# A change to a kernel

A Trainium2 kernel in raw Bass. Each change is traced through the code before it is run; then its result is given, and at the end why.

## The inputs

From the reference program:

~~~python
D_MODEL = 1024
BATCH = 1
SEQ = 512
DEPTH = 1
DEC_BATCH = 1
DEC_SEQ = 32
PAST_LEN = 128
CHUNK = 64
SSM_WIDTH = D_MODEL // 2
SSM_GROUP = 16
SSM_GROUPS = SSM_WIDTH // SSM_GROUP
SSM_STATE = 64
DT_MIN = 1e-3
DT_MAX = 1e-1
POOL_WIDTH = D_MODEL // 2
POOL_WINDOWS = (2, 4, 8, 16)
POOL_GROUPS = len(POOL_WINDOWS)
POOL_GROUP_IN = POOL_WIDTH // POOL_GROUPS
POOL_GROUP_OUT = D_MODEL // POOL_GROUPS
POOL_HIST = max(POOL_WINDOWS) - 1
N_BRANCHES = 2
IN_WIDTH = SSM_WIDTH + POOL_WIDTH + N_BRANCHES * D_MODEL
N_EXPERT_GROUPS = 4
EXPERTS_PER_GROUP = 8
N_EXPERTS = N_EXPERT_GROUPS * EXPERTS_PER_GROUP
TOP_K_INNER = 2
D_EXPERT = D_MODEL // 2
EPS = 1e-6
kernel_name = 'hybrid_s5_pool_hmoe_stream_step'
~~~

The reference program's inputs, by name, type and shape:

~~~text
x_prompt: float32 [1, 512, 1024]
x_sample: float32 [1, 32, 1024]
state_ssm_re: float32 [1, 1, 32, 64]
state_ssm_im: float32 [1, 1, 32, 64]
cache_pool: float32 [1, 1, 15, 512]
g_mix: float32 [1, 1024]
w_in: float32 [1, 1024, 3072]
ssm_a_re: float32 [1, 32, 64]
ssm_a_im: float32 [1, 32, 64]
ssm_log_dt: float32 [1, 32]
ssm_b_re: float32 [1, 32, 64, 16]
ssm_b_im: float32 [1, 32, 64, 16]
ssm_c_re: float32 [1, 32, 16, 64]
ssm_c_im: float32 [1, 32, 16, 64]
ssm_d: float32 [1, 32, 16]
w_glu_a: float32 [1, 512, 1024]
w_glu_b: float32 [1, 512, 1024]
pool_w: float32 [1, 4, 128, 256]
pool_scale: float32 [1, 1024]
w_out: float32 [1, 1024, 1024]
g_ffn: float32 [1, 1024]
w_router_group: float32 [1, 1024, 4]
w_router_expert: float32 [1, 1024, 4, 8]
w_exp_gate: float32 [1, 32, 1024, 512]
w_exp_up: float32 [1, 32, 1024, 512]
w_exp_down: float32 [1, 32, 512, 1024]
g_final: float32 [1024]
~~~

## The kernel

This version passes the check below. Parts that the changes do not touch are left out, as marked.

~~~python
from contextlib import ExitStack
import concourse.bass as bass
from concourse import mybir
ALU = mybir.AluOpType
ACT = mybir.ActivationFunctionType
F32 = mybir.dt.float32
I32 = mybir.dt.int32
X = mybir.AxisListType.X
P = 128
D = 1024
SEQ, DEC = 512, 32
NT = SEQ + DEC
# ... lines 13 to 18 left out
KD = D // P
L = 8
NC = NT // L
PC = SEQ // L
G, N, Q = 32, 64, 16
NJ = G // 2
# ... lines 25 to 29 left out
EXTRA = (NT + TILE - 1) // TILE - 1
# ... lines 31 to 34 left out
HALF = NT // 2
SLOT = 4096
UPW = HIST + SEQ + HIST + DEC
SC = NC - PC
HW = NC + 1
O_W = 0
O_CPOW = 3 * SLOT
O_D = O_CPOW + 2 * NJ * 9 * Q
O_F = O_D + 8 * NT
O_XNT = O_F + SLOT
O_SGS = O_XNT + KD * NT
O_XTOK = O_SGS + 8 * NT
O_GB = O_XTOK + TT * D
O_MISC = O_GB + D
O_USQ = O_MISC + 1728
O_V = O_USQ + G * NC
O_UT = O_V + 4 * NT
O_Z = O_UT + 4 * UPW
O_GC = O_Z + 4 * NT
# ... lines 54 to 60 stand in the diff
O_MT = O_XNT
O_PARROWS = O_SGS
O_SNAT = O_RATE = O_XTOK
O_HSH = O_RATE + NJ * PC
O_RTMP = O_HSH + 2 * NJ * HW
O_COS, O_SIN = O_XTOK + 4 * D, O_XTOK + 5 * D
O_UPT = O_UT
O_POOLW = O_USQ
O_GT = O_V
O_WIN = O_D + 5 * NT
O_HISTROWS = O_USQ + D
O_X2T = O_GC
O_XG, O_XGT, O_GU, O_YSB = O_XTOK + SLOT, O_GB, O_GC, O_GC + D
O_H = (O_XNT + SLOT, O_SGS + SLOT)
RING = (0, SLOT, O_D, O_F, O_SGS, O_USQ, O_UT, 2 * SLOT, O_CPOW, O_XNT, O_XTOK)
EARLY = 7
QUARTER = SLOT // 4
NS = len(RING)
NP = NE // 2
M_ID, M_PAR, M_HIST, M_PW, M_A4, M_TMP, M_SS, M_FIN, M_TRI, M_INV, M_MASK, M_EB = (
    0, 128, 228, 288, 576, 640, 1120, 1152, 1280, 1408, 1472, 1504)
# ... lines 82 to 92 stand in the diff
def emptied_by(owner, i):
    return sum(1 for _, o in TASKS[:i + 1] if o == owner)
def encoder_step(nc, a, out):
    ctx = ExitStack()
    with ctx:
        arena = ctx.enter_context(nc.sbuf_tensor("arena", [P, END], F32))
        ps = ctx.enter_context(nc.psum_tensor("ps", [P, 8, 512], F32))
        x2_rows = nc.dram_tensor("x2_rows", (NT, D), F32).ap()
# ... lines 101 to 106 stand in the diff
            return arena[row0:row0 + rows, offset:offset + words]
        def misc(offset, words, rows=P, row0=0):
            return at(O_MISC + offset, words, rows, row0)
        def slot(s):
            return at(s * SLOT, SLOT)
        def pair(i):
            return ps[:, 2 * (i % 4):2 * (i % 4) + 2, :]
        ident, tri = misc(M_ID, 128), misc(M_TRI, 128)
        prm = misc(M_PAR, 100)
        hist_t = misc(M_HIST, 60).rearrange("p (g c) -> p g c", g=4)
        powers = misc(M_PW, 288).rearrange("p (r t j) -> p r t j", r=2, t=9)
        a4 = misc(M_A4, 64).rearrange("p (j o i) -> p j o i", j=NJ, o=2)
        ss, rstd = misc(M_SS, TT), misc(M_SS + 8, TT)
        ss2 = misc(M_SS + 25, TT)
        fin_cols = misc(M_FIN, 64)
        inv = misc(M_INV, 60).rearrange("p (g c) -> p g c", g=4)
        diag16 = misc(M_MASK, 16)
        ones = misc(M_ONES, P)
        x_tok = at(O_XTOK, TT * D).rearrange("p (i d) -> p i d", i=TT)
        g_b = at(O_GB, D)
        xn_t = at(O_XNT, KD * NT).rearrange("p (k t) -> p k t", k=KD)
# ... lines 128 to 134 stand in the diff
        usq = at(O_USQ, G * NC)
        v = at(O_V, 2 * NJ * PC).rearrange("p (r j c) -> p r j c", r=2, j=NJ)
        vs = misc(M_TMP + 96, NJ * 2 * SC).rearrange("p (j r c) -> p j r c", j=NJ, r=2)
        cos_t, sin_t = (at(o, NJ * PC).rearrange("p (j c) -> p j c", j=NJ) for o in (O_COS, O_SIN))
        rate = at(O_RATE, NJ * PC).rearrange("p (j c) -> p j c", j=NJ)
        h_before = at(O_HSH, 2 * NJ * HW).rearrange("p (r j c) -> p r j c", r=2, j=NJ)
        flat_h = at(O_HSH, 2 * NJ * PC).rearrange("p (r j c) -> p r j c", r=2, j=NJ)
# ... lines 142 to 157 stand in the diff
        prod = at(O_PROD, NJ * 144)
        zeros = at(O_Z, D)
        xn_row = [at(O_XROW, D), at(O_XROW + D, D)]
        junk0 = at(O_JUNK0, D)
        scan_tmp = misc(M_TMP, 64).rearrange("p (j o i) -> p j o i", j=NJ, o=2)
        scan_red = misc(M_TMP + 64, 32).rearrange("p (j o) -> p j o", j=NJ)
        sig_b = [at(O_TEMP + n * NT, NT) for n in range(2)]
        t1 = [at(O_TEMP + (2 + n) * NT, NT) for n in range(2)]
        t2 = [at(O_TEMP + (4 + n) * NT, NT) for n in range(2)]
        win = [at(O_WIN + n * UPW, UPW) for n in range(2)]
        fin_rows = at(O_FIN, P, 64)
        hist_rows = at(O_HISTROWS, 2 * 512, HIST)
        w_r = at(O_WR, 8 * 36).rearrange("p (k n) -> p k n", k=KD)
        x2_t = [at(O_X2T + n * D, D).rearrange("p (k t) -> p k t", k=KD) for n in range(2)]
        junk1 = at(O_GB, D)
        ring = [at(o, SLOT) for o in RING]
        xg = at(O_XG, D)
        xg_t = at(O_XGT, D).rearrange("p (k t) -> p k t", k=KD)
# ... lines 176 to 182 left out
        places = [[O_MISC + M_PAR, O_MISC + M_SS], [O_CPOW + SLOT, O_D], [O_UT + SLOT, O_GC],
                  [O_USQ + SLOT, O_UT], [O_D + SLOT, O_F]]
# ... lines 185 to 200 left out
        g_x = at(O_CPOW + SLOT, KD)
        places[1][0] += KD
# ... lines 203 to 210 left out
        chosen, before = [small(NE) for _ in range(2)], small(NE)
# ... lines 212 to 214 left out
        y_row, x_row = small(NE).bitcast(I32), small(NP).bitcast(I32)
        slot_w = small(2, NE)
        counts = small(NE)
        ov_f, ov_entry = small(TT, 2), small(TT, 2, 4)
        ov_row = small(TT, 2).bitcast(I32)
        ov_tab, ov_unused = small(4), small(1)
        ov_y_row, ov_x_row = small(1).bitcast(I32), small(1).bitcast(I32)
        used_f = at(O_MISC + M_PAR, NE * EXTRA)[0:1].rearrange("p (e j) -> p e j", e=NE)
        ov_mul = at(O_MISC + M_PAR, TT * 2 * NE).rearrange("p (i k e) -> p i k e", i=TT, k=2)
        table = at(O_WR, NE * EXTRA + 8)[0:1].bitcast(I32)
        x_in = [sem(f"x_in{i}") for i in range(TT)]
        x_again, hist_out = sem("x_again"), sem("hist_out")
        small_in, b_loaded, c_loaded = sem("small_in"), sem("b_loaded"), sem("c_loaded")
        dt_ready = sem("dt_ready")
        g_in, w_stream, pw_in, wr_in = sem("g_in"), [sem(f"w_stream{n}") for n in range(4)], sem("pool_w_in"), sem("router_w_in")
# ... lines 230 to 235 stand in the diff
        squares, mean_sq, root, xn_ready = sem("squares"), sem("mean_sq"), sem("root"), sem("xn_ready")
        step_dve, step_pool, ss_ready = sem("step_dve"), sem("step_pool"), sem("ss_ready")
        bbd_ready, cpow_ready, s_ready = sem("bbd_ready"), sem("cpow_ready"), sem("s_ready")
        h_ready_y, fin_ready = sem("h_before_ready"), sem("fin_ready")
        halo_ready, z_ready = sem("halo_ready"), sem("z_ready")
        gated, merged = sem("gated"), sem("merged")
        out_done, x2_ready, x2_stored = sem("out_done"), sem("x2_ready"), sem("x2_stored")
        squares2, mean2, root2 = sem("squares2"), sem("mean2"), sem("root2")
        x2_turned, x2t_ready, lg_done = sem("x2_turned"), sem("x2t_ready"), sem("lg_done")
        neg_ready, exp_ready, chosen_ready = sem("neg_ready"), sem("exp_ready"), sem("chosen_ready")
        before_ready = sem("before_ready")
        val_taken = sem("slot_val_taken")
        rank_done, hot_ready, val_ready = sem("rank_done"), sem("slot_hot_ready"), sem("slot_val_ready")
        id_done, val_done, count_done = sem("slot_id_done"), sem("slot_val_done"), sem("count_done")
        rows_ready, slot_w_ready, counts_ready = sem("rows_ready"), sem("slot_w_ready"), sem("counts_ready")
# ... lines 251 to 266 left out
        def psum_waits(eng, name):
            eng.wait_ge(psum_ready, NUM[name] + 1)
# ... lines 269 to 271 left out
        def expert_w(e, kind):
            l = 3 * e + kind
            return ring[l % NS].rearrange("p (k n) -> p k n", k=4 if kind == 2 else KD), w_arr[l % NS], 16 * (l // NS + 1)
# ... lines 275 to 288 left out
        def _(sp):
# ... lines 290 to 296 left out
            stream = [(w_in[0], 8, "u3"), (w_in[2], 8, "gs3"), (w_in[3], 8, "gs7"), (w_in[1], 8, "up3"),
                      (w_in[4], 8, "gp3"), (w_in[5], 8, "gp7"), (glu[0], 4, "ga7"), (glu[1], 4, "gb7"), (w_out[0], 8, None)]
            def stream_in(b):
                src, k, _ = stream[b]
                sp.dma_start(w_slot(b % 3, k), src).then_inc(w_stream[b % 3], 16)
            stream_in(0)
# ... lines 303 to 308 left out
            small_load(dt_rows, a["ssm_log_dt"][0].rearrange("(j g) -> j g", g=2), small_in)
            small_load(par_rows[80:84, :], a["ssm_d"][0].rearrange("(b g) q -> b (g q)", b=4), small_in)
            small_load(par_rows[84:92, :], a["pool_scale"][0].rearrange("(m p) -> m p", p=P), small_in)
            small_load(par_rows[92:100, :], a["g_ffn"][0].rearrange("(k p) -> k p", p=P), small_in)
            small_load(cache_rows, a["cache_pool"][0, 0], small_in)
            for r, name in enumerate(("ssm_c_re", "ssm_c_im")):
                src = a[name][0].rearrange("(h j g) q n -> g h j q n", h=2, g=2)
                dst = c_in.rearrange("p (r h g n) -> p r h g n", r=2, h=2, g=2)
                for hh in range(2):
                    for g in range(2):
                        sp.dma_start(dst[:, r, hh, g, :], src[g, hh]).then_inc(c_loaded, 16)
            stream_in(1)
            for r, name in enumerate(("ssm_b_re", "ssm_b_im")):
                sp.dma_start(b_in[:, r], a[name][0].rearrange("(j g) n q -> (g n) j q", g=2)).then_inc(b_loaded, 16)
            stream_in(2)
# ... lines 324 to 330 stand in the diff
            for n, name in enumerate(("re_p", "im_p", "re_s", "im_s")):
                sp.dma_start(out[name].rearrange("a b (j g) n -> (a b j) (g n)", g=2),
                             fin_rows[16 * n:16 * n + 16, :]).then_inc(outs_done, 16)
            psum_waits(sp, "y3")
            sp.dma_start(pool_w.rearrange("p (g n) -> p g n", g=4),
                         a["pool_w"][0].rearrange("g p n -> p g n")).then_inc(pw_in, 16)
            for i in range(TT):
                sp.dma_start(x_tok[:ROWS[i], i, :], x_rows_in(i)).then_inc(x_again, 16)
            sp.dma_start(at(O_CPOW, SLOT).rearrange("p (k n) -> p k n", k=8), w_out[1]).then_inc(w_stream[3], 16)
            sp.wait_ge(emptied["act"], emptied_by("act", NUM["hist"]))
            for n, name in enumerate(("hist_p", "hist_s")):
                sp.dma_start(out[name][0, 0], hist_rows[:, n * 512:n * 512 + 512]).then_inc(hist_out, 16)
            psum_waits(sp, stream[4][2])
            stream_in(7)
            psum_waits(sp, "gp7")
            stream_in(8)
# ... lines 347 to 349 left out
            psum_waits(sp, "po7")
            sp.wait_ge(emptied["dve"], emptied_by("dve", NUM["po7"]))
# ... lines 352 to 386 left out
            sp.dma_start(x2_end[4][0:DEC], x2_rows[SEQ:NT]).then_inc(x2_back, 16)
# ... lines 388 to 408 left out
        def _(pool):
# ... lines 410 to 414 left out
            step(pool.memset(ident, 0.0))
            pool.affine_select(out=ident, in_=ident, compare_op=ALU.not_equal, fill=1.0, base=0,
# ... lines 417 to 426 left out
                for c in range(HIST):
                    last = pool.memset(inv[:, gi, c:c + 1], 1.0 / min(w, c + 1))
            last.then_inc(consts, 1)
            pool.memset(zeros, 0.0).then_inc(zero_ready, 1)
            pool.memset(bbd, 0.0).then_inc(toep_zero, 1)
            pool.wait_ge(zero_ready, 1)
            pool.dma_start(ov_rows.rearrange("(p n) c -> p (n c)", p=P), zeros[:, 0:NOV * 4 // P]).then_inc(rows_zeroed, 16)
            pool.wait_ge(taps_ready, 4)
            pool.dma_start(kd, k_sb).then_inc(taps_out, 16)
            pool.wait_ge(taps_out, 16)
            psum_waits(pool, "v3")
            pool.memset(toep, 0.0).then_inc(toep_zero, 1)
            pool.wait_ge(toep_zero, 2)
            taps = kd.rearrange("(g q) (b n) -> q b g n", q=Q, b=4)
            for s in range(L):
# ... lines 442 to 448 stand in the diff
            pool.wait_ge(h_ready_y, 2)
            for gi, w in enumerate(WINDOWS):
                pool.wait_ge(emptied["act"], emptied_by("act", NUM[f"up{gi}"]))
                pool.wait_ge(halo_ready, 2)
                src, span, n = up_t[:, gi, :], 1, 0
                while span < w:
                    dst = win[n % 2]
                    step(pool.tensor_tensor(dst[:, 2 * span - 1:UPW], src[:, 2 * span - 1:UPW],
                                            src[:, span - 1:UPW - span], ALU.add))
                    src, span, n = dst, 2 * span, n + 1
                z = z_t[:, gi, :]
                step(pool.tensor_scalar(z[:, 0:SEQ], src[:, HIST:HIST + SEQ], 1.0 / w, None, ALU.mult))
                step(pool.tensor_tensor(z[:, 0:HIST], src[:, HIST:2 * HIST], inv[:, gi, :], ALU.mult))
                step(pool.tensor_scalar(z[:, SEQ:NT], src[:, 2 * HIST + SEQ:UPW], 1.0 / w, None, ALU.mult))
                step(pool.tensor_tensor(z[:, 0:SEQ], z[:, 0:SEQ], up_t[:, gi, HIST:HIST + SEQ], ALU.subtract))
                pool.tensor_tensor(z[:, SEQ:NT], z[:, SEQ:NT], up_t[:, gi, 2 * HIST + SEQ:UPW],
                                   ALU.subtract).then_inc(z_ready, 1)
            pool.wait_ge(z_ready, 4)
            for m in range(8):
                pool.wait_ge(emptied["dve"], emptied_by("dve", NUM[f"ga{m}"]))
                pool.tensor_tensor(t1[m % 2], t1[m % 2], sgs[:, m, :], ALU.mult).then_inc(gated, 1)
                pool.wait_ge(gated, m + 1)
                pool.wait_ge(emptied["dve"], emptied_by("dve", NUM[f"po{m}"]))
                pool.tensor_tensor(m_t[:, m, :], t1[m % 2], t2[m % 2], ALU.add).then_inc(merged, 1)
            pool.wait_ge(emptied["dve"], emptied_by("dve", NUM["po7"]))
# ... lines 474 to 486 left out
            def gather(j):
                pool.indirect_dma_start(
                    out=xg, out_offset=None, in_=x2_rows,
                    in_offset=bass.IndirectOffsetOnAxis(ap=x_row[:, j:j + 1], axis=0),
                    bounds_check=NT - 1, oob_is_err=False).then_inc(xg_in[j % 2], 16)
# ... lines 492 to 496 left out
            for e in range(NE):
# ... lines 498 to 502 left out
                pool.indirect_dma_start(
                    out=y_parts, out_offset=bass.IndirectOffsetOnAxis(ap=y_row[:, e:e + 1], axis=0),
                    in_=y_sb[e % 2], in_offset=None, bounds_check=4 * NT - 1, oob_is_err=False).then_inc(y_stored[e % 2], 16)
# ... lines 506 to 517 left out
            def more(i, n):
# ... lines 519 to 522 left out
                pool.indirect_dma_start(
                    out=xg[0:TILE], out_offset=None, in_=x2_rows,
                    in_offset=bass.IndirectOffsetOnAxis(ap=ov_x_row[0:TILE], axis=0),
                    bounds_check=NT - 1, oob_is_err=False).then_inc(ov_x, 16)
                pool.wait_ge(y_ready, n + NE)
                pool.sem_inc(ov_seen, 1)
                pool.indirect_dma_start(
                    out=y_parts, out_offset=bass.IndirectOffsetOnAxis(ap=ov_y_row, axis=0),
                    in_=y_sb[0], in_offset=None, bounds_check=4 * NT - 1, oob_is_err=False).then_inc(ov_y, 16)
# ... lines 532 to 537 left out
        def _(act):
            def load(dst, src, s):
                act.dma_start(dst, src).then_inc(s, 16)
            def emptying(ins):
                ins.then_inc(emptied["act"], 1)
# ... lines 543 to 555 left out
            def turned_in(i):
                psum_waits(act, f"xt{i}")
                r = ROWS[i]
                src = pair(NUM[f"xt{i}"]).rearrange("p h (k t) -> p (h k) t", k=4)
                emptying(act.activation(xn_t[:, :, i * P:i * P + r], src[:, :, 0:r], ACT.Copy))
# ... lines 561 to 572 left out
            def evacuate(name, dst, func):
                psum_waits(act, name)
                emptying(act.activation(halves(dst), pair(NUM[name])[:, :, 0:HALF], func))
            def up_out(m):
                psum_waits(act, f"up{m}")
                src = pair(NUM[f"up{m}"])
                act.activation(up_t[:, m, HIST:HIST + HALF], src[:, 0, 0:HALF], ACT.Copy)
                act.activation(up_t[:, m, HIST + HALF:HIST + SEQ], src[:, 1, 0:SEQ - HALF], ACT.Copy)
                emptying(act.activation(up_t[:, m, 2 * HIST + SEQ:UPW], src[:, 1, SEQ - HALF:HALF], ACT.Copy))
            def y_out(r):
                psum_waits(act, f"y{r}")
                if r >= 2:
                    psum_waits(act, f"gt{r - 2}")
                dst = gc[r % 2].rearrange("c (t g h q) -> c h g t q", t=L, g=4, h=2)
                src = pair(NUM[f"y{r}"])[0:NC].rearrange("c h (g t q) -> c h g t q", g=4, t=L)
# ... lines 588 to 614 stand in the diff
            for m in range(8):
                psum_waits(act, f"gb{m}")
                if m >= 2:
                    act.wait_ge(emptied["dve"], emptied_by("dve", NUM[f"ga{m - 2}"]))
                act.activation(halves(sig_b[m % 2]), pair(NUM[f"gb{m}"])[:, :, 0:HALF], ACT.Sigmoid)\
                    .then_inc(emptied["act"], 1)
            load(g_x, a["g_ffn"][0].rearrange("(p k) -> p k", k=KD), g_x_in)
            def square(n, half):
                i = OUT_ORDER[n]
                act.wait_ge(x2_ready, 2 * n + half + 1)
                if n or half:
                    act.wait_ge(squares2, 2 * n + half)
                act.activation(junk1[:ROWS[i], half * F:(half + 1) * F], x_tok[:ROWS[i], i, half * F:(half + 1) * F],
                               ACT.Square, accum_out=(ss, ss2)[half][:ROWS[i], i:i + 1]).then_inc(squares2, 1)
            def turned_out(n, half):
# ... lines 630 to 634 left out
                act.activation(x2_t[n % 2][:, 4 * half:4 * half + 4, 0:r], src[:, :, 0:r], ACT.Copy).then_inc(x2t_ready, 1)
# ... lines 636 to 660 left out
            def gate_up_out(par, done, scale):
                act.wait_ge(gu_done, done)
                act.activation(gu_rows[par], ps[:, 2 + par, :], ACT.Copy, scale=scale).then_inc(gu_copied, 1)
# ... lines 664 to 696 left out
        def _(dve):
# ... lines 698 to 719 left out
            def empty(ins, read=False):
                taken[0] += 1
                ins.then_inc(emptied["dve"], 1)
                if read:
                    dve.wait_ge(emptied["dve"], taken[0])
# ... lines 725 to 736 left out
            def scaled(i):
                r = ROWS[i]
                if i >= 2:
                    psum_waits(dve, f"xt{i - 2}")
# ... lines 741 to 755 left out
            for g in range(2):
                dve.tensor_copy(par_rows[64:80, g * N:(g + 1) * N],
                                dt_rows[:, g:g + 1].to_broadcast((NJ, N))).then_inc(dt_ready, 1)
            psum_waits(dve, "par")
            pp = pair(NUM["par"])
            step(dve.tensor_copy(prm, pp[:, 0, 0:100]))
            empty(dve.tensor_copy(hist_t.rearrange("p g c -> p (g c)"), pp[:, 0, 128:188]), read=True)
# ... lines 763 to 822 left out
            for k in (1, 2, 4):
                shape = (P, k, NJ)
                tmp = misc(M_TMP + 320, k * NJ).rearrange("p (t j) -> p t j", t=k)
# ... lines 826 to 858 left out
            psum_waits(dve, "ct")
            empty(dve.tensor_copy(c_t.rearrange("p r j q -> p (r j q)"), pair(NUM["ct"])[:, 0, :]), read=True)
            dve.wait_ge(b_loaded, 32)
            wide = (P, NJ, Q)
            tmp = prod[:, 0:256].rearrange("p (j q) -> p j q", j=NJ)
# ... lines 864 to 866 left out
            bb = bbd.rearrange("p (j r g q) -> p r j g q", j=NJ, r=2, g=2)
# ... lines 868 to 871 left out
            big = (P, NJ, 9, Q)
            cp = [c.rearrange("p (j t q) -> p j t q", j=NJ, t=9) for c in cpow]
            tmp = prod.rearrange("p (j t q) -> p j t q", j=NJ, t=9)
            c_b = [c_t[:, r].unsqueeze(2).to_broadcast(big) for r in range(2)]
# ... lines 876 to 883 left out
            sn = s_nat.rearrange("p (j r s q) -> p r s j q", j=NJ, r=2, s=L)
            tmp = prod[:, 0:256].rearrange("p (j q) -> p j q", j=NJ)
            for s in range(L):
                p_re = pre[:, 7 - s].unsqueeze(2).to_broadcast(wide)
                p_im = pim[:, 7 - s].unsqueeze(2).to_broadcast(wide)
                cmul(sn[:, 0, s], sn[:, 1, s], p_re, p_im, bbar[:, 0], bbar[:, 1], tmp,
                     s_ready if s == L - 1 else None)
# ... lines 891 to 893 left out
            step(dve.tensor_copy(sin_t[:, :, 1], turn_im))
            k = 1
            while k < PC // 2:
                shape = (P, NJ, k)
                step_re, step_im = (turns[:, :, k:k + 1].to_broadcast(shape) for turns in (cos_t, sin_t))
                cmul(cos_t[:, :, k + 1:2 * k + 1], sin_t[:, :, k + 1:2 * k + 1], cos_t[:, :, 1:k + 1], sin_t[:, :, 1:k + 1],
                     step_re, step_im, prod[:, 0:NJ * k].rearrange("p (j c) -> p j c", j=NJ))
                k *= 2
            shape = (P, NJ, k - 1)
            step_re, step_im = (turns[:, :, k:k + 1].to_broadcast(shape) for turns in (cos_t, sin_t))
            cmul(cos_t[:, :, k + 1:], sin_t[:, :, k + 1:], cos_t[:, :, 1:k], sin_t[:, :, 1:k],
                 step_re, step_im, prod[:, 0:NJ * (k - 1)].rearrange("p (j c) -> p j c", j=NJ))
            psum_waits(dve, "kt")
            empty(dve.tensor_copy(k_sb, pair(NUM["kt"])[:, 0, :]), read=True)
            for b in range(4):
# ... lines 909 to 918 stand in the diff
            tt(length, length, part, ALU.add)
            ts(length, length, -0.5, ALU.mult, 1.5, ALU.add)
            tt(cos_t, cos_t, length, ALU.mult)
            tt(sin_t, sin_t, length, ALU.mult)
            step(dve.tensor_copy(rate, decay.unsqueeze(2).to_broadcast((P, NJ, PC))))
            step(dve.memset(rate[:, :, 0:1], 0.0))
            step(dve.memset(h_before[:, :, :, 0:1], 0.0))
            def before_sample():
                return prm[:, 32:64].rearrange("p (r j) -> p j r", r=2)
            def turn_back(r):
                psum_waits(dve, f"v{r}")
                both = pair(NUM[f"v{r}"])[:, :, 0:4 * NC].rearrange("p b (n r c) -> p b n r c", n=2, r=2)
                v_re, v_im = both[:, :, :, 0, 0:PC], both[:, :, :, 1, 0:PC]
                c_r, s_r, to_re, to_im = (x[:, 4 * r:4 * r + 4].rearrange("p (b n) c -> p b n c", b=2)
                                          for x in (cos_t, sin_t, v[:, 0], v[:, 1]))
# ... lines 934 to 938 left out
                src = pair(NUM[f"v{r}"])[:, :, 0:4 * NC].rearrange("p b (m c) -> p b m c", m=4)[:, :, :, PC:NC]
                empty(dve.tensor_copy(sample, src), read=True)
# ... lines 941 to 944 left out
            four = (P, NJ, 2, 2)
# ... lines 946 to 983 left out
            for r in range(2):
                last = dve.tensor_copy(h_before[:, r, :, PC + 1:NC], sample_h[:, r, :, 0:SC - 1])
# ... lines 986 to 992 left out
            dve.tensor_tensor(w_r, w_r, prm[:, 92:100].unsqueeze(2).to_broadcast((P, KD, 36)), ALU.mult).then_inc(wr_ready, 1)
            psum_waits(dve, "fin")
            empty(dve.tensor_copy(fin_rows, pair(NUM["fin"])[0:64, 0, 0:P]))
            for b in range(4):
                psum_waits(dve, f"gt{b}")
                dst = g_t[:, b, :].rearrange("p (c t) -> p t c", t=L)
                src = pair(NUM[f"gt{b}"])
                dve.tensor_copy(dst[:, 0:4], src[:, 0, 0:4 * NC].rearrange("p (t c) -> p t c", t=4))
                empty(dve.tensor_copy(dst[:, 4:8], src[:, 1, 0:4 * NC].rearrange("p (t c) -> p t c", t=4)))
            def halves(ap):
                return ap.rearrange("p (h t) -> p h t", h=2)
            for m in range(8):
                psum_waits(dve, f"ga{m}")
                dve.wait_ge(emptied["act"], emptied_by("act", NUM[f"gb{m}"]))
                if m >= 2:
                    dve.wait_ge(merged, m - 1)
                empty(dve.tensor_tensor(halves(t1[m % 2]), pair(NUM[f"ga{m}"])[:, :, 0:HALF], halves(sig_b[m % 2]),
                                        ALU.mult))
                psum_waits(dve, f"po{m}")
                empty(dve.scalar_tensor_tensor(out=halves(t2[m % 2]), in0=pair(NUM[f"po{m}"])[:, :, 0:HALF],
                                               scalar=prm[:, 84 + m:85 + m], in1=halves(sgp[:, m, :]),
# ... lines 1014 to 1133 left out
            def x_out(turned, t=P):
                dve.wait_ge(xt_done, turned)
                src = ps[:, 0:2, :].rearrange("p h (k t) -> p (h k) t", k=4)
                dve.tensor_tensor(xg_t[:, :, 0:t], src[:, :, 0:t], g_x.unsqueeze(2).to_broadcast((P, KD, t)),
                                  ALU.mult).then_inc(xt_ready, 1)
            dve.wait_ge(g_x_in, 16)
            for n in range(2):
                dve.wait_ge(xt_done, n + 1)
                dve.tensor_tensor(xg_t[:, :, n * TILE:(n + 1) * TILE], ps[:, n, :].rearrange("p (k t) -> p k t", k=KD),
                                  g_x.unsqueeze(2).to_broadcast((P, KD, TILE)), ALU.mult).then_inc(xt_ready, 1)
# ... lines 1144 to 1208 left out
        def _(pe):
            def begin(name):
                i = NUM[name]
                if i >= 4:
                    owner = TASKS[i - 4][1]
                    pe.wait_ge(emptied[owner], emptied_by(owner, i - 4))
                return pair(i)
            def end(ins):
                ins.then_inc(psum_ready, 1)
            pe.wait_ge(consts, 1)
            def turn_tile(i):
                dst, r = begin(f"xt{i}"), ROWS[i]
                pe.wait_ge(xn_ready, i + 1)
                for k in range(KD):
                    last = pe.transpose(dst[:, k // 4, (k % 4) * P:(k % 4) * P + r],
                                        xn_row[i % 2][:r, k * P:(k + 1) * P], ident[0:r, 0:r])
                end(last)
            def half_project(dst, w, m, hh):
                for k in range(KD):
                    last = pe.matmul(dst[:, hh, 0:HALF], w[:, k, m * P:(m + 1) * P],
                                     xn_t[:, k, hh * HALF:(hh + 1) * HALF], start=(k == 0), stop=(k == KD - 1))
# ... lines 1230 to 1236 left out
            u_0 = begin("u0")
            pe.wait_ge(emptied["act"], emptied_by("act", NUM["xt2"]))
# ... lines 1239 to 1242 left out
            dst = begin("par")
            pe.transpose(dst[:, 0, 0:100], par_rows, ident[0:100, 0:100])
            for g in range(4):
                last = pe.transpose(dst[:, 0, 128 + 15 * g:143 + 15 * g], cache_rows[:, g * P:(g + 1) * P],
                                    ident[0:HIST, 0:HIST])
            end(last)
            pe.wait_ge(emptied["act"], emptied_by("act", NUM["xt4"]))
            def project(name, w, rhs, m, kk):
                dst = begin(name)
                for hh in range(2):
                    for k in range(kk):
                        last = pe.matmul(dst[:, hh, 0:HALF], w[:, k, m * P:(m + 1) * P],
                                         rhs[:, k, hh * HALF:(hh + 1) * HALF], start=(k == 0), stop=(k == kk - 1))
                end(last)
            end(half_project(u_0, w, 0, 1))
            for m in range(1, 4):
                project(f"u{m}", w, xn_t, m, KD)
            pe.wait_ge(c_loaded, 16 * 8)
            dst = begin("ct")
            for n in range(4):
                last = pe.transpose(dst[:, 0, n * P:(n + 1) * P], c_in[:, n * P:(n + 1) * P], ident)
            end(last)
            for b in (1, 2):
                w = arrived(b)
                for m in range(4):
                    project(f"gs{m + 4 * (b - 1)}", w, xn_t, m, KD)
            dst = begin("kt")
            pe.wait_ge(bbd_ready, 4)
            pe.wait_ge(cpow_ready, 1)
            for j in range(NJ):
                for r in range(2):
                    last = pe.matmul(dst[32 * (j % 4):32 * (j % 4) + 32, 0, (j // 4) * P:(j // 4 + 1) * P],
                                     bbd[:, (2 * j + r) * 32:(2 * j + r + 1) * 32], cpow[r][:, j * 144:j * 144 + P],
                                     start=(r == 0), stop=(r == 1))
            end(last)
            pe.wait_ge(s_ready, 1)
            for r in range(4):
                dst = begin(f"st{r}")
                for n in range(8):
# ... lines 1282 to 1306 stand in the diff
                    j = 4 * r + n
                    for ri in range(2):
                        for g in range(2):
                            o = (2 * (n % 2) + ri) * NC
                            last = pe.matmul(dst[64 * g:64 * g + 64, n // 2, o:o + NC],
# ... lines 1312 to 1322 stand in the diff
                    j, o = 4 * r + n, slice(n * P, (n + 1) * P)
                    for g in range(2):
                        pe.matmul(dst[0:NC, g, o], usq[:, (2 * j + g) * NC:(2 * j + g + 1) * NC],
                                  toep[:, (2 * j + g) * P:(2 * j + g + 1) * P], start=True, stop=False)
                    for ri in range(2):
                        for g in range(2):
                            rows = slice(64 * g, 64 * g + 64)
                            last = pe.matmul(dst[0:NC, g, o], h_before[rows, ri, j, 0:NC],
                                             cpow[ri][rows, j * 144 + Q:j * 144 + Q + P], start=False, stop=(ri == 1))
                end(last)
            def g_block(b):
                dst = begin(f"gt{b}")
                pe.wait_ge(emptied["act"], emptied_by("act", NUM[f"y{b}"]))
                for t in range(L):
                    last = pe.transpose(dst[:, t // 4, (t % 4) * NC:(t % 4 + 1) * NC],
                                        gc[b % 2][:, t * P:(t + 1) * P], ident[0:NC, 0:NC])
                end(last)
            def history():
                dst = begin("hist")
                for n, c in enumerate((SEQ, UPW - HIST)):
                    for g in range(4):
                        last = pe.transpose(dst[0:HIST, n, g * P:(g + 1) * P], up_t[:, g, c:c + HIST], ident)
                end(last)
            pe.wait_ge(toep_in, 16 * L * 4)
            pe.wait_ge(h_ready_y, 1)
            y_block(0)
            y_block(1)
            dst = begin("fin")
            pe.wait_ge(fin_ready, 3)
            pe.wait_ge(h_ready_y, 2)
            end(pe.transpose(dst[0:64, 0, 0:P], fin_cols, ident))
            g_block(0)
            y_block(2)
            g_block(1)
# ... lines 1357 to 1365 stand in the diff
            w_a, w_b = arrived(6), arrived(7)
            pe.wait_ge(emptied["dve"], emptied_by("dve", NUM["gt3"]))
            pe.wait_ge(pw_in, 16)
            pe.wait_ge(z_ready, 4)
            for m in range(8):
                project(f"gb{m}", w_b, g_t, m, 4)
                project(f"ga{m}", w_a, g_t, m, 4)
                dst, g = begin(f"po{m}"), m // 2
                for hh in range(2):
                    last = pe.matmul(dst[:, hh, 0:HALF], pool_w[:, g * 256 + (m % 2) * P:g * 256 + (m % 2) * P + P],
                                     z_t[:, g, hh * HALF:(hh + 1) * HALF], start=True, stop=True)
                end(last)
            w0 = arrived(8)
            pe.wait_ge(w_stream[3], 16)
            w1 = at(O_CPOW, SLOT).rearrange("p (k n) -> p k n", k=8)
# ... lines 1381 to 1387 left out
            def turn_x2(n, half):
# ... lines 1389 to 1393 left out
                for k in range(4):
                    last = pe.transpose(ps[:, 4 + half, k * P:k * P + r], x_tok[:r, i, (4 * half + k) * P:(4 * half + k + 1) * P],
                                        ident[0:r, 0:r])
                last.then_inc(x2_turned, 1)
            def logits(n, half):
# ... lines 1399 to 1402 left out
                for k in range(4 * half, 4 * half + 4):
                    last = pe.matmul(ps[:r, 6, 0:36], x2_t[n % 2][:, k, 0:r], w_r[:, k, :], start=(k == 0), stop=(k == KD - 1))
# ... lines 1405 to 1434 left out
            first_bank = max(i for i in range(len(TASKS)) if i % 4 == 0)
            owner = TASKS[first_bank][1]
            pe.wait_ge(emptied[owner], emptied_by(owner, first_bank))
# ... lines 1438 to 1463 left out
            def keep_busy(times):
                for _ in range(times):
                    pe.matmul(ps[:, 3, :], ident, g_b[:, 0:F], start=True, stop=True)
# ... lines 1467 to 1477 left out
            def turn_half(n):
                blocks = xg.rearrange("t (q k) -> t k q", k=KD)
                part = slice(n * TILE, (n + 1) * TILE)
                for k in range(KD):
                    last = pe.transpose(ps[:, n, k * TILE:(k + 1) * TILE], blocks[part, k, :], ident[part, part])
                last.then_inc(xt_done, 1)
            def turn_x(rows):
                blocks = xg.rearrange("t (q k) -> t k q", k=KD)
                for k in range(KD):
                    turned = (ps[:, k // 4, (k % 4) * P:(k % 4) * P + rows], blocks[0:rows, k, :], ident[0:rows, 0:rows])
# ... lines 1488 to 1492 left out
            def gate_up(par, x_t, w_gate, w_up, pieces=None):
                for k in range(KD):
                    if pieces is not None and k % 2 == 0:
                        pe.wait_ge(gate_up_in[pieces][k // 2], 32)
                    for n, w in enumerate((w_gate, w_up)):
                        last = pe.matmul(ps[n * TILE:(n + 1) * TILE, 2 + par, :], x_t[:, k, :], w[:, k, :],
                                         start=(k == 0), stop=(k == KD - 1))
                last.then_inc(gu_done, 1)
            def turn_gate_up(par):
                blocks = gu_rows[par].rearrange("t (q k) -> t k q", k=4)
                for k in range(4):
                    last = pe.transpose(ps[:, 4 + par, k * P:(k + 1) * P], blocks[:, k, :], ident)
# ... lines 1505 to 1558 left out
            def more(i, n):
# ... lines 1560 to 1563 left out
                gate_up(0, xg_t[:, :, 0:TILE], ring[0].rearrange("p (k n) -> p k n", k=KD),
                        ring[1].rearrange("p (k n) -> p k n", k=KD))
# ... lines 1566 to 1571 left out
            def add(i, part, first, end):
                for half in range(2):
                    last = pe.matmul(ps[:, 2 * i + half, :], ident, part[:, half * F:(half + 1) * F], start=first, stop=end)
# ... lines 1575 to 1587 left out
_OUTS = [("y_prompt", (1, SEQ, D)), ("y_sample", (1, DEC, D)), ("re_p", (1, 1, G, N)), ("im_p", (1, 1, G, N)),
         ("hist_p", (1, 1, HIST, 512)), ("re_s", (1, 1, G, N)), ("im_s", (1, 1, G, N)), ("hist_s", (1, 1, HIST, 512))]
def kernel(**inputs):
# ... lines 1591 to 1596 left out
    for name in _INS:
        arr = _np.ascontiguousarray(inputs[name])
        arrays[f"in_{name}"] = arr
        args[name] = nc.dram_tensor(f"in_{name}", arr.shape, _mybir.dt.from_np(arr.dtype), kind="ExternalInput").ap()
    for name, shape in _OUTS:
        outs[name] = nc.dram_tensor(f"out_{name}", shape, F32, kind="ExternalOutput").ap()
# ... lines 1603 to 1605 left out
~~~

## The check

Each version is built for the chip and then run in the instruction-level simulator with its race detector on. The run must end, and the outputs must be finite and agree with the reference within bounds. A version can fail by a data race, a semaphore race, a deadlock, NaN or inf, wrong values, a read of memory that it has not written, or a refusal by the build. The simulator fills memory that was never written with NaN and refuses most reads of bytes that still belong to an earlier tile. The race detector takes semaphore waits and drains, with what follows from them, as order. Queue order serves between TensorE's matmuls and transposes, except in the row-tile case below; on another engine it does not order a compute instruction's write after an earlier compute instruction's read, whatever the distance. It also counts as data races, when nothing orders them, two engines on one PSUM bank and 32-partition quadrant, reads included; two matmuls from different row tiles of one tiling mode into one bank and quadrant; and two Pool instructions in which different Q7 cores both read or both write the same 16 partitions, the cores being counted from each operand's start partition. A wait on an engine's compute instruction covers its earlier compute instructions. Most reads of SBUF or PSUM bytes last written under another tensor's name are refused, padding included.

## Change 1, to the kernel above

~~~diff
--- before.py
+++ after.py
@@ -54,7 +54,7 @@
 O_WR = O_GC + 2 * L * P
 O_FIN = O_WR + 8 * 36
 END = O_FIN + P
-O_SGP = O_UC = O_XROW = O_D
+O_SGP = O_XROW = O_D
 O_JUNK0 = O_D + 2 * D
 O_PROD = O_D + 2 * D
 O_TOEP = O_ST = O_TEMP = O_F
@@ -82,11 +82,10 @@
 M_ONES = 1600
 TASKS = [(f"xt{i}", "act") for i in range(TT)] + [("par", "dve")] + [(f"u{m}", "act") for m in range(4)]
 TASKS += [("ct", "dve")] + [(f"gs{m}", "act") for m in range(8)]
-TASKS += [("kt", "dve")] + [(f"st{r}", "act") for r in range(4)] + [(f"uc{r}", "dve") for r in range(4)]
-TASKS += [("up0", "act")] + [(f"usq{r}", "act") for r in range(4)] + [("up1", "act")]
-TASKS += [(f"v{r}", "dve") for r in range(4)] + [("up2", "act"), ("up3", "act"), ("gp0", "act"), ("gp1", "act")]
+TASKS += [("kt", "dve")] + [(f"st{r}", "act") for r in range(4)] + [("up0", "act")]
+TASKS += [(f"v{r}", "dve") for r in range(4)] + [("up1", "act"), ("up2", "act"), ("up3", "act"), ("gp0", "act")]
 TASKS += [("y0", "act"), ("y1", "act"), ("fin", "dve"), ("gt0", "dve"), ("y2", "act"), ("gt1", "dve"), ("y3", "act"),
-          ("gt2", "dve"), ("hist", "act"), ("gp2", "act"), ("gt3", "dve")] + [(f"gp{m}", "act") for m in range(3, 8)]
+          ("gt2", "dve"), ("hist", "act"), ("gp1", "act"), ("gt3", "dve")] + [(f"gp{m}", "act") for m in range(2, 8)]
 for _m in range(8):
     TASKS += [(f"gb{_m}", "act"), (f"ga{_m}", "dve"), (f"po{_m}", "dve")]
 NUM = {name: i for i, (name, _) in enumerate(TASKS)}
@@ -101,6 +100,7 @@
         y_parts = nc.dram_tensor("y_parts", (4 * NT, F), F32).ap()
         ov_rows = nc.dram_tensor("ov_rows", (NOV, 4), F32).ap()
         kd = nc.dram_tensor("k_taps", (P, 512), F32).ap()
+        u_rows = nc.dram_tensor("u_rows", (P, 4 * L * NC), F32).ap()
         def sem(name):
             return ctx.enter_context(nc.semaphore(name))
         def at(offset, words, rows=P, row0=0):
@@ -128,7 +128,7 @@
         sgs = at(O_SGS, 8 * NT).rearrange("p (m t) -> p m t", m=8)
         sgp = at(O_SGP, 8 * NT).rearrange("p (m t) -> p m t", m=8)
         m_t = at(O_MT, 8 * NT).rearrange("p (m t) -> p m t", m=8)
-        u_t = at(O_UT, 4 * NT).rearrange("p (m t) -> p m t", m=4)
+        u_t = at(O_UT, 4 * NT).rearrange("p (m s c) -> p m s c", m=4, s=L)
         up_t = at(O_UPT, 4 * UPW).rearrange("p (g c) -> p g c", g=4)
         z_t = at(O_Z, 4 * NT).rearrange("p (g t) -> p g t", g=4)
         cpow = [at(O_CPOW + r * NJ * 144, NJ * 144) for r in range(2)]
@@ -142,16 +142,15 @@
         rot_tmp = [at(O_RTMP + n * 4 * PC, 4 * PC).rearrange("p (b n c) -> p b n c", b=2, n=2) for n in range(2)]
         s_nat, s_t = at(O_SNAT, 32 * P), at(O_ST, 32 * P)
         toep = at(O_TOEP, G * P)
-        uc = at(O_UC, L * 512)
         gc = [at(O_GC + n * L * P, L * P, NC) for n in range(2)]
         g_t = at(O_GT, 4 * NT).rearrange("p (b t) -> p b t", b=4)
         pool_w = at(O_POOLW, D)
         par_rows = at(O_PARROWS, 128, 100)
         dt_rows = at(O_PARROWS + 128, 2, NJ, 64)
         cache_rows = at(O_PARROWS + 256, 512, HIST)
-        c_in = at(O_USQ, 512)
-        c_t = at(O_USQ + 512, 512).rearrange("p (r j q) -> p r j q", r=2, j=NJ)
-        bbd = at(O_USQ + 1024, 1024)
+        c_in = at(O_GC, 512)
+        c_t = at(O_GC + 512, 512).rearrange("p (r j q) -> p r j q", r=2, j=NJ)
+        bbd = at(O_GC + 1024, 1024)
         b_in = at(O_V, 512).rearrange("p (r j q) -> p r j q", r=2, j=NJ)
         bbar = at(O_V + 512, 512).rearrange("p (r j q) -> p r j q", r=2, j=NJ)
         k_sb = at(O_V + 1024, 512)
@@ -230,6 +229,7 @@
         consts, zero_ready, rows_zeroed = sem("consts"), sem("zero_ready"), sem("rows_zeroed")
         route_consts, wr_ready = sem("route_consts"), sem("router_w_scaled")
         toep_zero, taps_ready, taps_out, toep_in = sem("toep_zero"), sem("taps_ready"), sem("taps_out"), sem("toep_in")
+        u_stored, usq_in = sem("u_rows_stored"), sem("usq_in")
         psum_ready = sem("psum_ready")
         emptied = {"act": sem("emptied_act"), "dve": sem("emptied_dve")}
         turned_v, scanned = sem("turned_v"), sem("scanned")
@@ -324,7 +324,15 @@
             sp.dma_start(w_r[:, :, 0:4], a["w_router_group"][0].rearrange("(k p) n -> p k n", p=P)).then_inc(wr_in, 16)
             sp.dma_start(w_r[:, :, 4:36],
                          a["w_router_expert"][0].rearrange("(k p) g e -> p k (g e)", p=P)).then_inc(wr_in, 16)
-            for b in (3, 4, 5, 6):
+            psum_waits(sp, stream[0][2])
+            stream_in(3)
+            sp.wait_ge(emptied["act"], emptied_by("act", NUM["u3"]))
+            sp.dma_start(u_rows, at(O_UT, 4 * NT)).then_inc(u_stored, 16)
+            sp.wait_ge(u_stored, 16)
+            by_step = u_rows.rearrange("(g q) (b s c) -> s q b g c", q=Q, b=4, s=L)
+            for s in range(L):
+                sp.dma_start(usq[Q * s:Q * s + Q].rearrange("q (b g c) -> q b g c", b=4, g=8), by_step[s]).then_inc(usq_in, 16)
+            for b in (4, 5, 6):
                 psum_waits(sp, stream[b - 3][2])
                 stream_in(b)
             sp.wait_ge(emptied["dve"], emptied_by("dve", NUM["fin"]))
@@ -442,7 +450,7 @@
                 dst = toep[16 * s:16 * s + 16].rearrange("q (b g n) -> q b g n", b=4, g=8)
                 for b in range(4):
                     pool.dma_start(dst[:, b, :, 16 * s:P], taps[:, b, :, 0:P - 16 * s]).then_inc(toep_in, 16)
-            psum_waits(pool, "uc3")
+            pool.wait_ge(u_stored, 16)
             pool.memset(up_t[:, :, 0:HIST], 0.0).then_inc(halo_ready, 1)
             pool.tensor_copy(up_t[:, :, HIST + SEQ:2 * HIST + SEQ], hist_t).then_inc(halo_ready, 1)
             pool.wait_ge(rows_zeroed, 16)
@@ -588,27 +596,24 @@
                 act.activation(dst[:, 0], src[:, 0], ACT.Gelu_apprx_tanh)
                 emptying(act.activation(dst[:, 1], src[:, 1], ACT.Gelu_apprx_tanh))
             for m in range(4):
-                evacuate(f"u{m}", u_t[:, m, :], ACT.Copy)
+                psum_waits(act, f"u{m}")
+                emptying(act.activation(u_t[:, m].rearrange("p s (h c) -> p h s c", h=2),
+                                        pair(NUM[f"u{m}"])[:, :, 0:HALF].rearrange("p h (c s) -> p h s c", s=L), ACT.Copy))
             for m in range(8):
                 evacuate(f"gs{m}", sgs[:, m, :], ACT.Sigmoid)
             for r in range(4):
                 psum_waits(act, f"st{r}")
                 emptying(act.activation(s_t[:, r * 1024:(r + 1) * 1024].rearrange("p (h n) -> p h n", h=2),
                                         pair(NUM[f"st{r}"]), ACT.Copy))
-            up_out(0)
-            for r in range(4):
-                psum_waits(act, f"usq{r}")
-                emptying(act.activation(usq[:, r * 8 * NC:(r + 1) * 8 * NC].rearrange("p (h n) -> p h n", h=2),
-                                        pair(NUM[f"usq{r}"])[:, :, 0:4 * NC], ACT.Copy))
-            for m in range(1, 4):
+            act.wait_ge(u_stored, 16)
+            for m in range(4):
                 up_out(m)
-            for m in range(2):
-                evacuate(f"gp{m}", sgp[:, m, :], ACT.Sigmoid)
+            evacuate("gp0", sgp[:, 0, :], ACT.Sigmoid)
             for r in range(4):
                 y_out(r)
             psum_waits(act, "hist")
             emptying(act.activation(hist_rows.rearrange("p (s n) -> p s n", s=2), pair(NUM["hist"])[0:HIST], ACT.Copy))
-            for m in range(2, 8):
+            for m in range(1, 8):
                 if m == 5:
                     act.wait_ge(z_ready, 4)
                 evacuate(f"gp{m}", sgp[:, m, :], ACT.Sigmoid)
@@ -909,10 +914,7 @@
                 lag0 = k_sb[:, b * P:b * P + Q]
                 dve.scalar_tensor_tensor(out=lag0, in0=diag16, scalar=d_col[:, b:b + 1], in1=lag0,
                                          op0=ALU.mult, op1=ALU.add).then_inc(taps_ready, 1)
-            for r in range(4):
-                psum_waits(dve, f"uc{r}")
-                empty(dve.tensor_copy(uc[0:NC].rearrange("c (g s q) -> c s g q", s=L, g=G)[:, 2 * r:2 * r + 2],
-                                      pair(NUM[f"uc{r}"])[0:NC].rearrange("c h (g q) -> c h g q", g=G)))
+            psum_waits(dve, "st3")
             length, part = flat_h[:, 0], flat_h[:, 1]
             tt(length, cos_t, cos_t, ALU.mult)
             tt(part, sin_t, sin_t, ALU.mult)
@@ -1282,25 +1284,10 @@
                     last = pe.transpose(dst[:, n // 4, (n % 4) * P:(n % 4 + 1) * P],
                                         s_nat[:, (8 * r + n) * P:(8 * r + n + 1) * P], ident)
                 end(last)
-            pe.wait_ge(emptied["act"], emptied_by("act", NUM["u3"]))
-            for r in range(4):
-                dst = begin(f"uc{r}")
-                for hh in range(2):
-                    for b in range(4):
-                        frames = u_t[:, b, :].rearrange("p (c s) -> p s c", s=L)[:, 2 * r + hh, :]
-                        last = pe.transpose(dst[0:NC, hh, b * P:(b + 1) * P], frames, ident)
-                end(last)
             w_up = arrived(3)
             project("up0", w_up, xn_t, 0, KD)
-            pe.wait_ge(emptied["dve"], emptied_by("dve", NUM["uc3"]))
-            for r in range(4):
-                dst = begin(f"usq{r}")
-                for n in range(8):
-                    last = pe.transpose(dst[:, n // 4, (n % 4) * NC:(n % 4 + 1) * NC], uc[0:NC, (8 * r + n) * P:(8 * r + n + 1) * P],
-                                        ident[0:NC, 0:NC])
-                end(last)
-            project("up1", w_up, xn_t, 1, KD)
-            pe.wait_ge(emptied["act"], emptied_by("act", NUM["usq3"]))
+            pe.wait_ge(emptied["act"], emptied_by("act", NUM["st3"]))
+            pe.wait_ge(usq_in, 16 * L)
             for r in range(4):
                 dst = begin(f"v{r}")
                 for n in range(4):
@@ -1312,11 +1299,10 @@
                                              s_t[:, (2 * j + ri) * P + 64 * g:(2 * j + ri) * P + 64 * g + 64],
                                              usq[:, (2 * j + g) * NC:(2 * j + g + 1) * NC], start=True, stop=True)
                 end(last)
-            for m in range(2, 4):
+            for m in range(1, 4):
                 project(f"up{m}", w_up, xn_t, m, KD)
             w_gp = [arrived(4), None]
-            for m in range(2):
-                project(f"gp{m}", w_gp[0], xn_t, m, KD)
+            project("gp0", w_gp[0], xn_t, 0, KD)
             def y_block(r):
                 dst = begin(f"y{r}")
                 for n in range(4):
@@ -1357,9 +1343,10 @@
             y_block(3)
             g_block(2)
             history()
-            project("gp2", w_gp[0], xn_t, 2, KD)
+            project("gp1", w_gp[0], xn_t, 1, KD)
             g_block(3)
-            project("gp3", w_gp[0], xn_t, 3, KD)
+            for m in (2, 3):
+                project(f"gp{m}", w_gp[0], xn_t, m, KD)
             w_gp[1] = arrived(5)
             for m in range(4, 8):
                 project(f"gp{m}", w_gp[1], xn_t, m - 4, KD)
~~~

### Trace

1. Hunks in order.
   - O_UC is dropped.
   - TASKS loses uc0-3 and usq0-3; up1 moves after v3, and gp1 moves between hist and gt3.
   - DRAM `u_rows` (128, 2176) is added.
   - u_t becomes (m, s, c).
   - c_in, c_t and bbd move from O_USQ to O_GC.
   - Semaphores u_stored and usq_in are added.
   - SP stores u_t, then loads usq with eight DMAs.
   - Pool's halo wait changes from uc3 to u_stored.
   - ACT writes u_t permuted, waits on u_stored, and evacuates up0-3, gp0, y0-3, hist, gp1-7.
   - DVE's uc copies become `psum_waits(dve, "st3")`.
   - PE drops the two transpose passes, waits on st3 and usq_in, and reorders up and gp.

2. Does PE issue in TASKS order? The printed order is kt, st0-3, up0, v0-3, up1-3, gp0, y0, y1, fin, gt0, y2, gt1, y3, gt2, hist, gp1, gt3, gp2, gp3, gp4-7. TASKS gives the same list. ACT's subsequence is st0-3, up0-3, gp0, y0-3, hist, gp1-7, as coded. DVE's is kt, v0-3, fin, gt0-3. All `emptied_by` counts therefore refer to the intended copies.

3. Do bank reuses stall? `begin` waits on task i-4: v0 on st1, v3 on up0, up1 on v0, gp0 on v3, y0 on up1, fin on up3, gt0 on gp0, y2 on y0, gt1 on y1, y3 on fin, gt2 on gt0, hist on y2, gp1 on gt1, gt3 on y3, gp2 on gt2, gp3 on hist. Each owner can empty that task without a later PE task. `y_out(2)` needs gt0 and `y_out(3)` needs gt1, both issued before y2 and y3. No cycle appears.

4. Can SP hang? It issues stream_in(0..2) first, then waits for psum u3, issues block 3 into slot 0, waits for ACT's u3 copy, stores, waits u_stored 16, and issues eight loads. The u tasks need block 0 and small loads already issued. gs0-7 use blocks 1 and 2, also issued. Block 4 then waits for gs3, block 5 for gs7 and block 6 for up3. up3 needs block 3 and v0-3, and v needs usq_in, already issued. Block 7 waits for gp3, which follows gt3; SP's earlier waits (fin, y3, hist) do not depend on block 7. The chain ends.

5. Is the new u_t store ordered? ACT writes u_t[:, m] with `emptying`; SP waits for the u3 count, and a wait on ACT's instruction covers u0-u2. up_t aliases u_t at O_UT, so overwriting it early would be a race. ACT has `act.wait_ge(u_stored, 16)` before up_out(0), and Pool has `pool.wait_ge(u_stored, 16)` before the halo memset. The Trainium skill's DMA page says that only the full 16 means that the data has landed; a single DMA increments u_stored, so 16 is unambiguous. Closed on both engines.

6. Is the load of usq ordered? SP waits u_stored before reading u_rows, so DRAM write-then-read is covered by the semaphore and not by queue order. Eight DMAs add 128 to usq_in; PE waits `16 * L` = 128, the complete total, so no partial mix can satisfy it. usq occupies O_USQ..+2176. c_in, c_t and bbd have left that range, so an early landing during ct or kt strikes none of their bytes. pool_w and hist_rows come after y3 and hist, when usq has been read.

7. Are the indices right? HALF = 272 = 34*8. The source `p h (c s) -> p h s c` has shape (128, 2, 8, 34), and the destination `p s (h c) -> p h s c` has the same, with c = 34h + c'. Time 272h + 8c' + s lands at (s, 34h + c'), as the chunk transpose did. by_step[s] is (q 16, b 4, g 8, c 68); the destination is row 16s+q, column (8b+g)*68+c. For s = 0 rows 0-15, s = 3 rows 48-63, s = 7 rows 112-127. Channel b*128 + 16g + q is group 8b+g, member q. v reads usq column (2j+g)*NC with row (s q), matching the removed uc/usq result. All 128 rows and 2176 columns are written.

8. Are the new operands legal? The ACT copy has three free dimensions, like `y_out`'s `c g t q` slices, and is fp32 throughout. The DMAs on SP neither cast nor accumulate, and the destination steps partitions only in dim 0. The source has four steps: q 2176, b 544, g 34816, c 1. The toep loads are split over b, and the c loads over g and hh, leaving three dimensions each. Does the builder cap a DMA at three? No printed line states a cap, and the Trainium skill does not say. Descriptors are 16*4*8 = 512 runs of 272 bytes per DMA, far below 65,535 per engine. This remains an open risk.

9. Is O_GC free for the moved buffers? 512 + 512 + 1024 = 2048 = 2*L*P, ending at O_WR, so w_r is untouched. zeros at O_Z takes 1024 words of 2176, ending before O_GC. The first later writer is y_out(0) into gc[0]. It waits for psum y0, which PE reaches after kt (reader of bbd) and ct (reader of c_in). DVE's last read of c_t precedes cpow_ready, on which kt waits. x2_t comes much later. Pool memsets bbd and signals toep_zero; DVE's wait is in an omitted stretch, but neither that wait nor the name changed.

10. What went with the removed uc waits? flat_h at O_XTOK+1024 overlaps s_nat (O_XTOK..+4096), read by the st transposes. uc0 used to imply that they were done; `psum_waits(dve, "st3")` now does. rate and rot_tmp in the same range are written later. The usq3 wait also implied ACT's s_t copies; the new `emptied_by("act", NUM["st3"])` replaces it. toep overlays s_t, and Pool still waits for v3.

11. Does sgp at O_D race with prod or xn_row? gp0 covers O_D..+544, formerly xn_row, read by the xt tasks. gp0's `begin` waits for DVE's emptying of v3, after the printed prod uses in the cos/sin build. gp1-4 come later still, and the win area at O_D+2720 keeps its `m == 5` wait on z_ready. That closes.

12. Do k_sb and v collide? k_sb is read by Pool's tap DMA and overlaid by turn_back's v writes. The ordering line would be in omitted lines; the removed uc waits never ordered that DMA, so the change takes nothing away.

13. Weighing: order, counts, addresses and lifetimes close on printed lines. The riskiest new access is up_t overwriting u_t under the store, closed by `act.wait_ge(u_stored, 16)` and its Pool twin. The residual doubt is the four-step source of the usq DMAs, a build refusal if a cap exists. The forecast is a pass, with that refusal as the main alternative.

Verdict before the run: it passes the check (chance of passing: 62 in 100).

### Result

The version passed the check. It also gave the right result on a Trainium2 chip.

## Why change 1 passed

A near version failed with a data race:

~~~text
RaceCondition: Single-core race (core 0)
WRITE(arena) without proper synchronization with prior op READ(arena) which is PE instruction #282, but this WRITE is only synchronized with PE instructions through #273.
Prior Instruction I-3339 :  PE Matmult wait:S[emptied_act]>=16 out=[dt.float32@ps_set+1024:[[4096, 128], [1, 128]]] in=[dt.float32@arena_set+40192:[[53208, 128], [1, 128]], dt.float32@arena_set+35072:[[53208, 128], [1, 128]]] start_tensor_calc=True stop_tensor_calc=True is_transpose=True tile_size=(128, 128) tile_position=(0, 0) 
[cut]
~~~

From that version to this one:

~~~diff
--- before.py
+++ after.py
@@ -915,4 +915,5 @@
                 dve.scalar_tensor_tensor(out=lag0, in0=diag16, scalar=d_col[:, b:b + 1], in1=lag0,
                                          op0=ALU.mult, op1=ALU.add).then_inc(taps_ready, 1)
+            psum_waits(dve, "st3")
             length, part = flat_h[:, 0], flat_h[:, 1]
             tt(length, cos_t, cos_t, ALU.mult)
~~~

The riskiest place is DVE's write to `length`, `flat_h[:, 0]`. `O_HSH` is `O_XTOK` + 16·64 = 34048 + 1024 = 35072, and `s_nat` spans 34048 to 38144. `length` therefore covers `s_nat` blocks 8 to 15, which the `st1` transposes read; `part` covers blocks 16 to 23, read by `st2`.

`psum_waits(dve, "st3")` keeps this right. It stands before the first `tt(length, ...)`, and by the check's rule a wait on an engine's compute instruction covers its earlier compute instructions, so all the `st` transposes precede the write.

The near version lacks only that line. Its message names a PE transpose reading `arena_set+35072` into `ps_set+1024`. That is `st1`'s first block: task 21, banks 2 and 3. Its wait `S[emptied_act]>=16` matches `gs6`. The write is not printed; it is likely `tt(length, cos_t, cos_t, ALU.mult)`. The cover through #273 fits `kt`'s last matmul: eight `st0` transposes follow, then #282.

Before the change, `psum_waits(dve, f"uc{r}")` gave this order, because PE issued the `uc` transposes after `st3`. The rule (a write after another engine's read needs a wait) comes from the check and the message. The near version on a chip: not run.

The trace in hindsight. Step 10 decided it: it named `flat_h` over `s_nat`, the `st` transposes as readers, and `psum_waits(dve, "st3")` as the replacement for the removed order. The pass removes step 8's risk for these DMAs: the builder accepted the source written with four steps, and the chip gave the right result with it. Step 9 rests partly on left-out lines (DVE's wait for the `bbd` memset and its last read of `c_t`), and so does step 12 (the order of `v` writes after the tap DMA). Step 11 speaks only of printed `prod` uses. The pass shows no fault there, though the lines remain unprinted. Step 13 ranked the store under `up_t` as the riskiest access; the near run points to step 10's overlap instead.

To carry over. When a removed block contained waits, list the reads by other engines that those waits also ordered. Check that each later write over the same arena words, computed from the offsets, still has a wait that covers them.
